# A change to a kernel

A Trainium2 kernel in raw Bass. Each change is traced through the code before it is run; then its result is given, and at the end why.

## The inputs

From the reference program:

~~~python
D_MODEL = 1024
BATCH = 1
SEQ = 512
DEPTH = 2
MEM_LEN = 256
EPS = 1e-6
SSM_HEADS = 16
SSM_HEAD_DIM = 64
D_SSM = SSM_HEADS * SSM_HEAD_DIM
SSM_GROUPS = 4
SSM_STATE = 128
SSM_CONV = 4
SSM_CHUNK = 128
CONV_CH = D_SSM + 2 * SSM_GROUPS * SSM_STATE
MLA_HEADS = 16
QK_NOPE = 64
QK_ROPE = 32
V_DIM = 64
Q_LORA = 384
KV_LORA = 256
D_ATTN = MLA_HEADS * V_DIM
ROPE_THETA = 10000.0
Q_BLOCK = 128
D_MIX = D_SSM + D_ATTN
_O1 = D_SSM
_O2 = _O1 + CONV_CH
_O3 = _O2 + SSM_HEADS
_O4 = _O3 + Q_LORA
_O5 = _O4 + KV_LORA
D_IN = _O5 + QK_ROPE
IN_SPLITS = (_O1, _O2, _O3, _O4, _O5)
MEM_HEADS = 4
MEM_HEAD_DIM = D_MODEL // MEM_HEADS
D_FF = 2816
FFN_CONV = 3
CTX_LEN = 256
GRID_W = 64
N_MIXERS = 3
HEAD_DIM = 64
N_HEADS = D_MODEL // HEAD_DIM
N_KV_HEADS = max(1, N_HEADS // 4)
NA_WIN_H = 8
NA_WIN_W = 16
NA_QCOLS = 16
NA_KCOLS = NA_QCOLS + NA_WIN_W
SWA_RADIUS = 128
D_FF_2 = ((8 * D_MODEL // 3 + 127) // 128) * 128
CONV_W = 3
RMS_EPS = 1e-6
NEG_INF = -1e30
def setup_inputs(seed=0):
    out = dict(first_inputs(seed))
    for name, value in second_inputs(seed + 1).items():
        if name != "x":
            out[name + "_2"] = value
    return out
def setup_inputs(seed=0):
    import zlib
    import numpy as np
    out = dict(_drawn_inputs(seed))
    spreads = {}
    factors = {'ssm_norm': 3.758,
     'q_norm': 4.401,
     'attn_out_norm': 3.351,
     'norm_mem_q': 8.0,
     'norm_mem_kv': 8.0,
     'norm_ffn': 3.464,
     'ffn_conv_b': 3.363,
     'g_attn_2': 8.0,
     'g_ffn_2': 6.501,
     'na_g_q_2': 8.0,
     'na_g_k_2': 8.0,
     'na_rpb_2': 6.698,
     'swa_g_q_2': 8.0,
     'swa_g_k_2': 8.0,
     'swa_sink_2': 8.0,
     'ffn_conv_b_2': 6.983}
    for name, (base, spread) in spreads.items():
        noise = np.random.default_rng([zlib.crc32(name.encode()), seed]).standard_normal(out[name].shape)
        drawn = base * np.exp(spread * noise) if base else spread * noise
        out[name] = jnp.asarray(drawn.astype(out[name].dtype))
    for name, factor in factors.items():
        out[name] = (out[name] * factor).astype(out[name].dtype)
    return out
~~~

## The kernel

This version passes the check below. Parts that the changes do not touch are left out, as marked.

~~~python
from contextlib import ExitStack
import numpy as np
import concourse.bass as bass
from concourse import mybir
F32 = mybir.dt.float32
F32R = mybir.dt.float32r
I32 = mybir.dt.int32
ALU = mybir.AluOpType
ACT = mybir.ActivationFunctionType
AX = mybir.AxisListType
P = 128
SEQ, CTX, DM = 512, 256, 1024
LAYERS = 2
KD = DM // P
QB = SEQ // P
EPS = 1e-6
SSM_HEADS, SSM_DIM, GROUPS, STATE = 16, 64, 4, 128
PER_GROUP = SSM_HEADS // GROUPS
# ... lines 19 to 21 left out
QL, KVL = 384 // P, 256 // P
MLA_HEADS, PAIRS = 16, 8
# ... lines 24 to 27 left out
HEADS, HD, KV_HEADS = 16, 64, 4
KV_CHUNKS = KV_HEADS * HD // P
GRID_W, WIN_H, WIN_W = 64, 8, 16
# ... lines 31 to 33 left out
TILE = 1024
# ... lines 35 to 62 left out
        self.tile0, self.split0, self.chunk0, self.n_m, self.n_k = tile0, split0, chunk0, n_m, abs(n_k)
        self.split = key[0] not in WHOLE
        self.per_m = -(-n_k // 8) if n_k else 1
        self.tiles = n_m * self.per_m if n_k >= 0 else 2 * self.n_k // 2
        self.done = tile0 + self.tiles
        self.pairs = n_k < 0
        self.bank = KV_CHUNKS if key == ("kc", 1) else 0
        self.used, self.used0 = ("tile_used", split0) if self.split else ("raw_used", tile0)
def place_linears():
    at, tile, split, chunk = {}, 0, 0, 0
    for key, n_m, n_k in linears():
        lin = at[key] = Linear(key, tile, split, chunk, n_m, n_k)
# ... lines 75 to 78 left out
        lin.freed = chunk
    return at, tile
def columns():
    at, n = {}, 0
    def add(name, k):
        nonlocal n
        at[name] = n
# ... lines 86 to 105 left out
def build(nc, a_stream, a_x, a_mem, a_ctx, a_pos, a_cols, a_const, a_bias, a_mod, a_out):
    L, n_tiles = place_linears()
    COL, n_cols = columns()
    with ExitStack() as stack:
# ... lines 110 to 135 left out
        cols = sb("cols", [P, n_cols])
# ... lines 137 to 142 left out
        top2 = sb("top2", [P, 2, 2])
# ... lines 144 to 146 left out
        esink = sb("esink", [P, 2, 2])
# ... lines 148 to 160 left out
        ps = stack.enter_context(nc.psum_tensor("ps", [P, 8, 512], F32))
# ... lines 162 to 173 left out
        def col(key, i=0):
# ... lines 175 to 228 left out
        k2 = cut(4096, KD, SEQ + CTX)
# ... lines 230 to 233 left out
        na_prob = [quarters[:, 2 * s:2 * s + 2, :].rearrange("p a b -> p (a b)") for s in range(2)]
        na_probT = [cut(20480 + 1024 * s, 1024) for s in range(2)]
# ... lines 236 to 238 left out
        S = {}
        for name in ("mem_in", "pos_in", "cols_in", "const_in", "tables_in", "ctx_in", "stored", "tile_used", "lin_free",
# ... lines 241 to 243 left out
                     "mla_inv", "mla_pn", "sc_done", "biased", "max_raw", "nm_ready", "p_done", "ri_ready", "pn_done", "pt_done",
                     "pt_ready", "pv_done", "dt_a", "dt_d", "tcol", "xs_t", "xd_evac", "xd2_ready", "b_t", "b_evac", "cb_done",
                     "cb_evac", "csb_done", "rows_split", "out_rows", "out_scaled", "part_out", "z_high", "z_rest", "ecs_ready", "anti_added", "e_ready", "prev_first", "m_ready", "st_done", "prev_step",
# ... lines 247 to 253 stand in the diff
        mod_landed = [sem(f"mod_landed{i}") for i in range(MOD_TILES)]
        x_in = [sem(f"x_in{k}") for k in range(KD)]
        def wait(eng, name, value):
            if not isinstance(value, int) or value > 0:
                eng.wait_ge(S[name] if isinstance(name, str) else name, value)
# ... lines 259 to 269 left out
        class Norm:
# ... lines 271 to 301 left out
            def ready(self, k):
# ... lines 303 to 306 left out
        def pre_high_act(act, pre, ready, chunks):
            for k in chunks:
                for name, value in ready(k):
                    wait(act, name, value)
                act.activation(pre.high[k], x[:, k, :], ACT.Identity, scale=pre.gain_of(k)).then_inc(S["pre_high"], 1)
        def pre_rest_dve(dve, pre, chunks):
            for k in chunks:
                dve.wait_ge(S["pre_high"], pre.at + k + 1)
                dve.scalar_tensor_tensor(out=pre.rest[k], in0=x[:, k, :], scalar=pre.gain_of(k), in1=pre.high[k].bitcast(F32),
                                         op0=ALU.mult, op1=ALU.subtract).then_inc(S["pre_rest"], 1)
        def pre_scale_dve(dve, pre, lin, nm, to, name):
            dve.tensor_copy(rstd[:, :], nm.rows()).then_inc(S["pre_rows"], 1)
# ... lines 319 to 322 left out
        def squares_act(act, nm, src, ready, chunks=None, before={}):
# ... lines 324 to 344 left out
        def norm_pe(pe, nm, only=None):
            wait(pe, "std_ready", nm.i)
            wait(pe, "var_ready", nm.exact0)
            parts = [(std[:, :nm.w], "sq_added", nm.add0 + nm.adds)] if nm.adds else []
# ... lines 349 to 416 left out
        def scale_dve(dve, nm, src, gain_of, dst, chunks=None, ready=lambda k: ()):
# ... lines 418 to 536 left out
        def rests(eng, lin, also=None, twins=False):
# ... lines 538 to 550 left out
        def highs(act, lin, then={}, made=0):
# ... lines 552 to 559 left out
        def banks_of(lin, n_tok=4):
# ... lines 561 to 602 left out
        def linear_pe(pe, lin, rhs, width, ready=lambda k: (), hook=None, midway=None, after=None, finish=True, head=1, twin=None, pre=None, between={}, banks=None, made=0):
# ... lines 604 to 606 left out
            def chunk(i, j):
                first = isinstance(i, int) and i == 0 and j == 0
# ... lines 609 to 615 left out
                for k in range(lin.n_k):
# ... lines 617 to 619 left out
                    if first:
                        for name, value in ready(k):
                            wait(pe, name, value)
# ... lines 623 to 638 left out
            def step(i, js):
                for j in js:
                    first = isinstance(i, int) and i == 0
# ... lines 642 to 660 left out
        def hooks(**at):
            def hook(i, j, u=4):
# ... lines 663 to 665 left out
        def linear_each(eng, lin, op, half=None, tail=False, head=1, ahead=0):
# ... lines 667 to 669 left out
            def chunk(i, j):
# ... lines 671 to 677 left out
                elif half:
                    half(eng, lin, i, j + 2)
                op(i, j, i * u + j)
            if lin.n_m >= u:
                def step(i):
                    for j in range(u):
                        chunk(i, j)
# ... lines 685 to 691 stand in the diff
                if t_in == 0 and after is None:
                    wait(pe, "lin_free", lin.chunk0)
                slot_at = (lin.tile0 + t) % 2
                pe.wait_ge(S["raw_half"], lin.split0 + t + 1)
                for kk in range(per):
                    if kk == per // 2:
                        pe.wait_ge(S["raw_used"], lin.tile0 + t + 1)
                    k = t_in * per + kk
                    part = slice(kk * width, (kk + 1) * width)
                    for name, value in ready(k) if t < KD // per else ():
# ... lines 702 to 709 stand in the diff
                        pe.matmul(out, x_h, w_rest[:, slot_at, part], start=False, stop=False)
                        mm = pe.matmul(out, x_r, w_high[:, slot_at, part], start=False, stop=k == KD - 1)
                    if kk == per // 2 - 1:
                        mm.then_inc(S["tile_half"], 1)
# ... lines 714 to 720 stand in the diff
                if t in then:
                    then[t]()
# ... lines 723 to 729 stand in the diff
                        act.activation(dst(t // per), ps[:, at:at + n_tok, :width], ACT.Copy).then_inc(S["lin_free"], 1)
        class Pass:
            def __init__(self, n, u0, units):
                self.n, self.u0, self.units = n, u0, units
                self.scores, self.turned = (4 * 512, 5 * 512), (6 * 512, 7 * 512)
# ... lines 735 to 743 left out
        def heads_of(a):
            return slice(a * HD, (a + 1) * HD)
        def att_pe(pe, A, p, half, par, first, last, fill={}):
            def scores(un, u0, n):
                wait(pe, "p_done", u0 + (n - 1))
                for name, value in un.get("ready", ()):
                    wait(pe, name, value)
                for (lo, hi) in un["keys"]:
                    for c, (q_op, k_op) in enumerate(un["qk"]):
                        mm = pe.matmul(psf[:, A.scores[n % 2] + lo:A.scores[n % 2] + hi], q_op, k_op(lo, hi),
                                       start=c == 0, stop=c == len(un["qk"]) - 1)
                mm.then_inc(S["sc_done"], 1)
            def turn(un, u0, n):
                if "pn" in un:
                    pe.wait_ge(S["pn_done"], un["pn"])
                else:
                    pe.wait_ge(S["p_done"], u0 + (n + 1))
# ... lines 761 to 765 left out
            def values(un, u0, n):
                pe.wait_ge(S["pt_ready"], u0 + (n + 1))
                for name, value in un.get("o_free", ()):
                    wait(pe, name, value)
# ... lines 770 to 796 left out
        def att_dve(dve, A, p, half, par, first, last, then={}):
# ... lines 798 to 826 left out
        def att_act(act, A, p, half, par, first, last, then={}):
# ... lines 828 to 854 left out
        MLA_UNITS, MEM_UNITS, NA_UNITS, SWA_UNITS = 2 * QB, MEM_HEADS * QB, QB + CTX // P, QB
        per_layer = PAIRS * MLA_UNITS + MEM_UNITS
        U_MLA = [l * per_layer for l in range(LAYERS)]
        U_MEM = [l * per_layer + PAIRS * MLA_UNITS for l in range(LAYERS)]
        U_NA = LAYERS * per_layer
# ... lines 860 to 863 left out
        INV_NA = LAYERS * MEM_UNITS
        INV_SWA = INV_NA + PAIRS * NA_UNITS
        inv_wide = cut(22528, 2, P)
# ... lines 867 to 883 left out
        lat_high, lat_rest = lat_spaces[:QL + KVL], lat_spaces[QL + KVL:]
        mw_space = hc_parts[:, 0:6, :].rearrange("p a b -> p (a b)")
        SECTIONS = [(0, QL * P), (QL * P, 2 * QL * P), (2 * QL * P, (2 * QL + KVL) * P)]
        mw_high = [mw_space[:, 0:QL * P], mw_space[:, 2 * QL * P:3 * QL * P], rstd_parts[:, 0:KVL * P]]
        mw_rest = [mw_space[:, QL * P:2 * QL * P], mw_space[:, 3 * QL * P:4 * QL * P], rstd_parts[:, KVL * P:2 * KVL * P]]
# ... lines 889 to 971 left out
            def scores(un):
                wait(pe, "p_done", un.at - 2 if un.u >= 3 else first)
                if un.b == 0:
                    pe.wait_ge(S["q_evac"], un.head + 1)
                    pe.wait_ge(S["k_evac"], un.pair + 1)
                s = 2 * un.par + un.a
                pe.matmul(un.scores, qT[:, s, un.b * P:un.w], kT[:, s, 0:un.w], start=True, stop=True).then_inc(S["sc_done"], 1)
# ... lines 979 to 1144 left out
                pool.tensor_tensor(lat_rest[k], small[:, k, :], lat_high[k].bitcast(F32), ALU.subtract).then_inc(S["lat_rest"], 1)
# ... lines 1146 to 1509 left out
        at = 0
# ... lines 1511 to 1515 left out
        for key in (("up2", 0), ("upc", 0), ("up2", 1)):
            TAPS_AT[key] = at
            at += (FTAPS - 2) * 2 * FF
        def taps_dve(dve, lin, base0, taps0, width, taps, then=None, half=None, head=1):
# ... lines 1520 to 1535 left out
        def up_act(act, lin, key_w, key_b, base_tap, pair0, width, down, then=None, head=1, pre=None):
# ... lines 1537 to 1557 left out
        def up_pool(pool, lin, pair0, width, down, split=True, then=None, head=1, ahead=0):
# ... lines 1559 to 1582 left out
        D_AT, at = {}, 0
        for key in (("down", 0), ("down", 1), ("down2", 0), ("downc", 0), ("down2", 1)):
# ... lines 1585 to 1587 left out
        def down_pe(pe, key, width, ready, hook={}, last_bank=()):
# ... lines 1589 to 1612 left out
        def down_tiles(lin, eng, body, used=True):
# ... lines 1614 to 1630 left out
        def down_act(act, key, pair0, width, then={}, inputs_first=False):
# ... lines 1632 to 1641 left out
        def down_dve(dve, key, to, width, gate=None, then={}, split=False, first={}):
# ... lines 1643 to 1666 left out
        def down_pool(pool, key, then={}, inputs=None):
# ... lines 1668 to 1676 left out
        OC_BANKS = [0, 1, 2, 3, 5, 6, 7, 3]
        def residual_dve(dve, lin, to, width, gate=None, then=None, half=None, banks=None):
# ... lines 1679 to 1773 left out
        def copy_act(act, lin, to, width, func=ACT.Copy, scale=1.0, then={}, skip=0):
# ... lines 1775 to 1792 left out
        def out_pe(pe, l, hook={}):
# ... lines 1794 to 1825 left out
        def out_residual_dve(dve, l, to, tiles, then={}):
# ... lines 1827 to 1832 left out
                dve.tensor_tensor(to[:, m, :], to[:, m, :], ps[:, m % 4, :], ALU.add).then_inc(S["lin_free" if scan else "part_out"], 1)
# ... lines 1834 to 1851 left out
        def mem_pass(l):
            def units(p, half, par):
                out = []
                for hd in range(MEM_HEADS):
                    for b in range(QB):
                        qs = slice(b * P, (b + 1) * P)
                        out.append(dict(
                            w=MEM, keys=[(0, MEM)], add=[], pn=l * MEM_UNITS + hd * QB + b + 1,
                            ready=[("lin_free", L["mq", l].chunk0 + 2 if b == 0 else L["mq", l].freed)] if hd == 0 and b < 2 else [],
# ... lines 1861 to 1881 left out
        N = []
        for l in range(LAYERS):
            N.append(dict(mix=Norm(KD, SEQ, DM, True, bank=5, tail=4 if l else 0, turned=4), q=Norm(QL, SEQ, QL * P, True, halves=False),
                          kv=Norm(KVL, SEQ, KVL * P, True, bank=5, halves=False),
# ... lines 1886 to 1902 left out
        QK_AT, at = {}, 0
        for key in (("qc", 0), ("kc", 0), ("q", 0), ("k", 0), ("q", 1), ("k", 1), ("kc", 1)):
# ... lines 1905 to 1912 left out
        def qk_pe(pe, key, rhs, width, ready=lambda k: (), also=None, after=None, midway=None, finish=True):
            q0 = QK_AT[key]
            def hook(i, j):
# ... lines 1916 to 1929 left out
        def qk_act(act, key, width, scaled, behind_first=None):
            q0 = QK_AT[key]
            scale, bias = (1.0, "hd_eps") if scaled else (1.0 / HD, "eps")
            def op(i, j, m):
                if not (isinstance(i, int) and i == 0):
                    act.wait_ge(S["qsq_mm"], q0 + i * 4 + (j - 3))
                ins = act.activation(sq[:, j, :width], ps[:, L[key].bank + j, :width], ACT.Square)
                if key[1] == 0:
                    ins = act.activation(conv_parts[:, j, :width], ps[:, L[key].bank + j, :width], ACT.Square)
# ... lines 1939 to 1946 left out
        def qk_dve(dve, key, width, dst, gain_of, then=None, squares=False):
# ... lines 1948 to 1950 left out
            def op(i, j, m):
                dve.wait_ge(S["lin_free"], L[key].chunk0 + m)
# ... lines 1953 to 1966 left out
        class Duo:
            def __init__(self, u0, inv0, blocks, prob, probT, evac, ready, turn_ready, value_ready={}, last_probT=None):
                self.u0, self.inv0, self.blocks, self.evac = u0, inv0, blocks, evac
                self.last_probT = last_probT
                self.prob, self.probT, self.ready, self.turn_ready, self.value_ready = prob, probT, ready, turn_ready, value_ready
                self.units = []
                for n, block in enumerate(blocks):
                    for heads in [(0, 1)] if block.w <= 512 else [(0,), (1,)]:
                        self.units.append(Unit(n, block, heads, len(self.units)))
            def block_done(self, n):
                un = self.units[n]
                return un.block if un.heads[-1] == 1 else None
            def scores(self, n):
                un, at = self.units[n], n % 2 * 1024
                return psf[:, at:at + un.step * len(un.heads)].rearrange("p (a k) -> p a k", a=len(un.heads))[:, :, 0:un.w]
            def turned(self, n):
                un = self.units[n]
                return psf[:, TURNED:TURNED + un.step * len(un.heads)].rearrange("p (a k) -> p a k", a=len(un.heads))[:, :, 0:un.w]
            def turned_to(self, n):
                return self.cut(self.last_probT if self.last_probT and n >= len(self.units) - LAST_UNITS else self.probT, n)
            def cut(self, tiles, n):
                un = self.units[n]
                return tiles[n % len(tiles)][:, 0:un.step * len(un.heads)].rearrange("p (a k) -> p a k", a=len(un.heads))[:, :, 0:un.w]
# ... lines 1990 to 1998 left out
        def early_output(pe, lin, rhs, ready):
            def products(m, *chunks):
                t = lin.tile0 + m
                for k in chunks:
# ... lines 2003 to 2006 left out
                    pe.wait_ge(S["o_rest"], ready(k))
                    block = slice(k * P, (k + 1) * P)
                    mm = three(pe, ps[:, lin.bank + m, :], w_high[:, t % 2, block], w_rest[:, t % 2, block], *rhs(k), k == 0, k == KD - 1)
                    if k == 3:
                        mm.then_inc(S["tile_half"], 1)
                    elif k == KD - 1:
                        mm.then_inc(S["tile_used"], 1)
            def behind():
                products(1, *range(KD - 1))
# ... lines 2016 to 2031 stand in the diff
                un = D.units[n]
                for i in range(len(un.heads)):
# ... lines 2034 to 2036 left out
            def spread(n):
# ... lines 2038 to 2040 left out
                pe.wait_ge(S["inv_wide"], D.inv0 - INV_NA + v + 1)
                wait(pe, "inv_row", D.inv0 - INV_NA + v)
                pe.transpose(psf[:, INVERSE:INVERSE + P], inv_wide[:, v % 2, :], ident).then_inc(S["inv_spread"], 1)
            def values(n):
# ... lines 2045 to 2052 left out
                for b in range(block.w // P):
                    for a in range(2):
                        pT = D.turned_to(n)[:, a, :] if block.w <= 512 else D.turned_to(n - 1 + a)[:, 0, :]
                        mm = pe.matmul(psf[heads_of(a), VALUES:VALUES + P], block.v(b, a), pT[:, b * P:(b + 1) * P],
# ... lines 2057 to 2075 stand in the diff
            values(N - 2)
            fill[1]()
            spread(N - 1)
            values(N - 1)
            fill[2]()
        def duo_exps_act(act, D, n):
            un = D.units[n]
            act.wait_ge(S["nm_ready"], D.u0 + n + 1)
            wait(act, "pt_done", D.u0 + n - 1)
            wait(act, "ri_ready", D.inv0 + un.block - 1)
            for i, a in enumerate(un.heads):
                ins = act.activation(D.cut(D.prob, n)[:, i, :], D.scores(n)[:, i, :], ACT.Exp, bias=top2[:, un.block % 2, a:a + 1],
                                     accum_out=sum2[:, un.block % 2, a:a + 1])
            ins.then_inc(S["p_done"], 1)
        def duo_copy_act(act, D, n):
# ... lines 2091 to 2093 left out
            act.activation(D.turned_to(n), D.turned(n), ACT.Copy).then_inc(S["pt_ready"], 1)
        def duo_inverse_dve(dve, D, v):
            wait(dve, "inv_wide", D.inv0 - INV_NA + v - 1)
            dve.reciprocal(inv2[:, v % 2, :], sum2[:, v % 2, :]).then_inc(S["ri_ready"], 1)
        def duo_wide_pool(pool, D, v):
            pool.wait_ge(S["ri_ready"], D.inv0 + v + 1)
            wait(pool, "inv_spread", D.inv0 - INV_NA + v - 1)
            pool.tensor_copy(inv_wide[:, v % 2, :].rearrange("p (a d) -> p a d", a=2),
                             inv2[:, v % 2, :].unsqueeze(2).to_broadcast([P, 2, HD])).then_inc(S["inv_wide"], 1)
# ... lines 2103 to 2119 left out
        def na_blocks():
            out = []
            for p in range(PAIRS):
                cols_of = lambda a, p=p: slice(p * P + a * HD, p * P + (a + 1) * HD)
                def values(b, cols_of=cols_of):
                    def of_(kb, a):
                        if kb >= 2:
                            return v2[:, QB + kb - 2, cols_of(a)]
                        if b in (0, 3):
                            return v2[:, (0 if b == 0 else 2) + kb, cols_of(a)]
                        return v2_shifted[:, b - 1 + kb, cols_of(a)]
                    return of_
                lat, con = {}, []
                for b in range(QB):
                    q = lambda hs, p=p, b=b: q2[hs, p, b * P:(b + 1) * P]
                    k = [(0, 512, NA_AT[b])] if NA_AT[b] + NA_KEYS == SEQ else [(0, NA_KEYS, NA_AT[b]), (NA_KEYS, NA_KEYS + CTX, SEQ)]
                    to = by_columns(h[:, p, :], True)[:, :, 2 * b:2 * b + 2, :]
                    lat[b] = Block(p, (p, p), NA_KEYS + CTX, q, k, values(b), to, lambda v: v.rearrange("p (g r c) -> p r g c", g=2, c=STRIPE),
                                   [(0, NA_KEYS, bias_of[p % 2][:, :, b, :])])
                for b in range(CTX // P):
                    q = lambda hs, p=p, b=b: qc2[hs, p, b * P:(b + 1) * P]
                    con.append(Block(p, (p, p), CTX, q, [(0, CTX, SEQ)], lambda kb, a, cols_of=cols_of: v2[:, QB + kb, cols_of(a)],
# ... lines 2142 to 2149 stand in the diff
            for a in range(2):
                pool.dma_start(bias_of[p % 2][:, a, :, :], a_bias[2 * p + a]).then_inc(bias_in[p % 2], 16)
        def na_pool(pool):
            pool.wait_ge(S["tile_used"], L["v", 0].split0 + L["v", 0].tiles)
            def shift(half, lower):
                cs = slice(half * 512, half * 512 + 512)
                if lower:
                    pool.tensor_copy(v2_shifted[64:P, :, cs], v2[0:64, 1:4, cs]).then_inc(S["shifted"], 1)
                else:
                    pool.tensor_copy(v2_shifted[0:64, :, cs], v2[64:P, 0:3, cs]).then_inc(S["shifted"], 1)
            for half in range(2):
                pool.wait_ge(S["lin_free"], L["v", 0].chunk0 + half + 1)
# ... lines 2162 to 2165 left out
            for v in range(blocks):
                if v <= 2:
                    pool.wait_ge(S["shifted"], 2 + v)
# ... lines 2169 to 2176 left out
                if v == blocks - LAST_UNITS:
                    pool.wait_ge(S["pv_done"], U_NA + blocks - LAST_UNITS)
# ... lines 2179 to 2181 left out
        def na_dve(dve):
            added = [0]
            def top(n):
                un = NA.units[n]
                dve.wait_ge(S["sc_done"], U_NA + n + 1)
                for lo, hi, bias in un.of.add:
                    dve.wait_ge(bias_in[un.of.p % 2], 32 * (un.of.p // 2 + 1))
                    part = NA.scores(n)[:, :, lo:hi]
                    dve.tensor_tensor(part, part, bias, ALU.add).then_inc(S["biased"], 1)
                    added[0] += 1
                    dve.wait_ge(S["biased"], B_NA + added[0])
                dve.tensor_reduce(top2[:, un.block % 2, un.c], NA.scores(n), AX.X, ALU.max, negate=True).then_inc(S["nm_ready"], 1)
            def inverse(v):
                dve.wait_ge(S["p_done"], U_NA + v + 1)
# ... lines 2196 to 2199 left out
            N = len(NA.units)
            for n in range(N + 3):
# ... lines 2202 to 2208 left out
                if p and at in (4, 5) and n < N:
# ... lines 2210 to 2212 left out
        def na_act(act):
            def high_of_pair(p, context):
                to, of_ = (oc_high, hc) if context else (o_high, h)
# ... lines 2216 to 2223 stand in the diff
                p, at = divmod(n, NA_UNITS)
                if p and at in (3, 4) and n < N:
                    high_of_pair(p - 1, at == 4)
                if n == N - LAST_UNITS:
# ... lines 2228 to 2230 left out
        ROT0 = KD + KV_CHUNKS
        def rope2_chunk(m):
            return q2[:, m, :] if m < KD else k2[:, m - KD, 0:SEQ]
        def rope2_pe(pe, m):
            pe.wait_ge(S["lin_free"], L["q", 1].chunk0 + m + 1 if m < KD else L["k", 1].chunk0 + m - KD + 1)
            wait(pe, "rot_sin", m - 1)
            pe.matmul(ps[:, 6 + m % 2, :], K("rot"), rope2_chunk(m), start=True, stop=True).then_inc(S["rot_mm"], 1)
        def rope2_dve(dve, m):
            dve.wait_ge(S["rot_mm"], m + 1)
            wait(dve, "roped", m - 3)
# ... lines 2241 to 2243 left out
            dve.tensor_tensor(rope2_chunk(m), rope2_chunk(m), conv[:, m % 4, :], ALU.add).then_inc(S["roped"], 1)
# ... lines 2245 to 2247 left out
        def key_slots(kv):
            own, turned = kv // 2, KV_CHUNKS + kv // 2
            return (own, turned) if kv % 2 == 0 else (turned, own)
        def turn_keys_pool(pool):
            pool.wait_ge(S["raw_used"], L["v", 1].done)
            for c in range(KV_CHUNKS):
# ... lines 2254 to 2262 stand in the diff
                kv = p // 2
                for b in range(QB):
# ... lines 2265 to 2272 left out
                    def values(kb, a, kv=kv, lo_b=lo_b, win=win):
                        return v2_swa[:, lo_b + kb if kb * P < win else QB + kb - win // P, kv * HD:(kv + 1) * HD]
                    qs = slice(b * P, (b + 1) * P)
# ... lines 2276 to 2282 stand in the diff
            for v in range(blocks):
                duo_wide_pool(pool, SWA, v)
                early_rest_pool(pool, L["o", 1], v - (blocks - SWA_UNITS))
        def swa_pe(pe):
            duo_pe(pe, SWA, early_output(pe, L["o", 1], pair_of(of(o_high), HP), lambda k: O_SWA + k + 1))
        def swa_dve(dve):
            added = [0]
            def top(n):
                un, c = SWA.units[n], SWA.units[n].c
                at, v = 2 * un.of.p, un.block % 2
                dve.wait_ge(S["sc_done"], U_SWA + n + 1)
                for lo, hi, mask in un.of.add:
                    part = SWA.scores(n)[:, :, lo:hi]
                    dve.tensor_tensor(part, part, mask.unsqueeze(1).to_broadcast([P, len(un.heads), P]), ALU.add).then_inc(S["biased"], 1)
                    added[0] += 1
                dve.wait_ge(S["biased"], B_SWA + added[0])
                dve.tensor_reduce(raw2[:, v, c], SWA.scores(n), AX.X, ALU.max, negate=True).then_inc(S["max_raw"], 1)
                dve.wait_ge(S["max_raw"], n + 1)
                dve.tensor_tensor(top2[:, v, c], raw2[:, v, c], nsink[:, at + c.start:at + c.stop], ALU.min).then_inc(S["nm_ready"], 1)
            def inverse(n):
# ... lines 2303 to 2305 left out
                dve.wait_ge(S["p_done"], U_SWA + n + 1)
                dve.wait_ge(S["sink_exp"], n + 1)
                dve.tensor_tensor(sum2[:, v % 2, :], sum2[:, v % 2, :], esink[:, v % 2, :], ALU.add).then_inc(S["sum_ready"], 1)
# ... lines 2309 to 2316 left out
            N, per = len(SWA.units), len(SWA.units) // PAIRS
            for n in range(N + 3):
                if n < N:
# ... lines 2320 to 2322 left out
                if 1 <= n <= N:
                    inverse(n - 1)
# ... lines 2325 to 2342 stand in the diff
                    high_of_pair(n // per - 1)
                if n == N - LAST_UNITS:
                    first_high(act, L["o", 1])
            high_of_pair(PAIRS - 1)
        def of(t, w=None):
# ... lines 2348 to 2350 left out
        def tokens_of(high_of, rest_of):
            def lhs(k, tok):
                at = slice(tok * P, (tok + 1) * P)
                return high_of(k)[:, at], rest_of(k)[:, at]
            return lhs
        X, H, HC, CX, MH = of(x), of(h), of(hc), of(ctx), of(m_h)
        HP, HCP = of(h_parts), of(hc_parts)
# ... lines 2358 to 2360 left out
        def freed(lin):
# ... lines 2362 to 2401 left out
        block = stack.enter_context(nc.Block())
# ... lines 2403 to 2418 left out
        def _(pe):
            pe.wait_ge(S["const_in"], 16)
            for l in range(LAYERS):
# ... lines 2422 to 2429 left out
                else:
                    def mix_sums():
                        pe.wait_ge(S["lin_free"], L["down", l - 1].freed)
# ... lines 2433 to 2451 left out
                hook = mod_down_pe(pe, l)
                if l == LAYERS - 1:
                    def context():
                        pe.wait_ge(S["lin_free"], L["down", l].chunk0 + 4)
# ... lines 2456 to 2461 left out
            for l in range(LAYERS):
                n = N2[l]
                v_w = 512 if l == 0 else KV_HEADS * HD
                if l == 0:
                    lat, con = rest_of(rest_na), rest_of(rest_na_ctx)
                    rows_pe(pe, L["vc", l], tokens_of(HCP, con), CTX // P, v_w, n["ac"].split,
                            {0: lambda: norm_pe(pe, final, range(4, KD)), 1: lambda: (spread_pe(pe, final), spread_pe(pe, n["a"]))},
                            after={bank: halves_done for bank in range(4)})
                    pe.wait_ge(S["blocks_ready"], 2)
                    sums = qk_pe(pe, ("qc", l), pair_of(HCP, con), CTX, after=banks_of(L["vc", l], CTX // P), finish=False)
                    sums = qk_pe(pe, ("kc", l), pair_of(HCP, con), CTX, after=banks_of(L["qc", l]), midway=sums, finish=False)
# ... lines 2473 to 2480 stand in the diff
                              hook=hooks(c0=lambda: norm_pe(pe, n["f"])), after=banks_of(L["o", l]), banks=OC_BANKS)
                    linear_pe(pe, L["up2", l], pair_of(HP, rest_of(rest_ffn)), SEQ, n["f"].split,
                              after={b: L["oc", l].chunk0 + KD - OC_BANKS[::-1].index(b) for b in range(4)})
                    down_pe(pe, ("down2", l), SEQ, lambda half: [("std_ready", n["fc"].i + 1)] if half else [],
                            {6: lambda: norm_pe(pe, n["fc"])})
                    linear_pe(pe, L["upc", l], pair_of(HCP, rest_of(rest_ctx)), CTX, n["fc"].split, head=NEXT,
                              after={m: L["down2", l].chunk0 + 4 for m in range(4)},
                              hook=hooks(c9=lambda: norm_pe(pe, N2[1]["a"]), c11=lambda: spread_pe(pe, N2[1]["a"])))
                    down_pe(pe, ("downc", l), CTX, lambda half: N2[1]["a"].ready(KD - 1) if half else [])
                else:
                    def rotate(first):
                        return lambda m: rope2_pe(pe, first + m - 2) if 0 <= first + m - 2 < ROT0 else None
                    lat, con = rest_of(rest_ffn), rest_of(rest_ctx)
                    def context_sums():
                        pe.wait_ge(S["lin_free"], L["downc", 0].freed)
                        norm_pe(pe, n["ac"])
                    sums = qk_pe(pe, ("q", l), pair_of(HP, lat), SEQ, n["a"].split, after={m: L["downc", 0].chunk0 + 4 for m in range(4)},
                                 midway=(6, context_sums), also=rotate(0), finish=False)
                    sums = qk_pe(pe, ("k", l), pair_of(HP, lat), SEQ, after=banks_of(L["q", l]), midway=sums, also=rotate(KD), finish=False)
                    sums = qk_pe(pe, ("kc", l), pair_of(HCP, con), CTX, n["ac"].split, also=rotate(ROT0),
# ... lines 2501 to 2507 stand in the diff
                    spread_pe(pe, n["f"], 3)
                    linear_pe(pe, L["up2", l], pair_of(HP, rest_of(rest_ffn)), SEQ, twin=n["f"])
                    down_pe(pe, ("down2", l), SEQ, lambda half: ())
        @block.vector
        def _(dve):
            for l in range(LAYERS):
                n = N[l]
# ... lines 2515 to 2582 left out
            dve.tensor_scalar(nsink[:, :], cols[:, COL["sink"]:COL["sink"] + HEADS], -1.0, None, ALU.mult).then_inc(S["nsink_ready"], 1)
            for l in range(LAYERS):
                n = N2[l]
                if l == 0:
                    def end(k):
# ... lines 2588 to 2623 left out
        def _(act):
# ... lines 2625 to 2726 left out
            for l in range(LAYERS):
                n = N2[l]
                v_w = 512 if l == 0 else KV_HEADS * HD
                v_to = v2 if l == 0 else v2_swa
                context_to = lambda half: v_to[:, QB:, half * v_w:(half + 1) * v_w]
                latents_to = lambda half: v_to[:, 0:QB, half * v_w:(half + 1) * v_w]
                if l == 0:
                    def tops(*chunks):
                        return lambda: high_act(act, n["a"], HP, shift_of(l, SH1, 0), moved, chunks)
                    rows_act(act, L["vc", l], CTX // P, v_w, context_to, {
                        0: lambda: (root_act(act, final), root_act(act, n["a"])), 1: tops(0), 2: tops(1), 3: tops(2), 4: tops(3), 5: tops(4, 5),
                        6: tops(6), 7: tops(7)})
                    act.wait_ge(S["rest_ready"], n["a"].half0 + KD)
                    qk_act(act, ("qc", l), CTX, True)
# ... lines 2741 to 2747 stand in the diff
                    then[0] = lambda: root_act(act, n["f"])
                    highs(act, L["oc", l], then)
                    high_act(act, n["f"], HP, shift_of(l, SH2, 0), chunks=[KD - 1])
                    act.wait_ge(S["rest_ready"], n["f"].half0 + KD)
                    up_act(act, L["up2", l], ("f2conv_w", l), ("f2conv_b", l), 1, PAIR0["up2", l], SEQ, ("down2", l))
                    then = {2 + q: lambda q=q: squares_act(act, n["fc"], CX, freed(L["oc", l]), [2 * q, 2 * q + 1]) for q in range(4)}
# ... lines 2754 to 2760 left out
                    squares_act(act, N2[1]["ac"], CX, freed(L["downc", l]), range(4, KD))
                    root_act(act, N2[1]["ac"])
                    high_act(act, N2[1]["ac"], HCP, shift_of(1, SH1, 1), chunks=range(0, 5))
                else:
                    qk_act(act, ("q", l), SEQ, True, lambda: high_act(act, N2[1]["ac"], HCP, shift_of(1, SH1, 1), chunks=range(5, KD)))
# ... lines 2766 to 2772 stand in the diff
                    high_act(act, n["f"], HP, shift_of(l, SH2, 0))
                    up_act(act, L["up2", l], ("f2conv_w", l), ("f2conv_b", l), 1, PAIR0["up2", l], SEQ, ("down2", l))
                    down_act(act, ("down2", l), PAIR0["up2", l], SEQ)
            for k in range(KD):
                for name, value in freed(L["down2", LAYERS - 1])(k):
                    wait(act, name, value)
# ... lines 2779 to 2781 left out
        def _(pool):
# ... lines 2783 to 2785 left out
            def na_first_bias(i, j):
                if (i, j) == (1, 0):
                    pool.wait_ge(S["lin_free"], L["k", 0].freed)
# ... lines 2789 to 2839 left out
def tiles_of(w):
    k, m = w.shape
    nk, nm = k // P, m // P
    per = -(-nk // 8)
# ... lines 2844 to 2846 left out
def row_tiles_of(w):
    k, m = w.shape
    width = min(512, m)
    per = TILE // width
# ... lines 2851 to 2854 left out
def pack_stream(a):
# ... lines 2856 to 2860 left out
    half, rot = ROPE // 2, np.r_[ROPE // 2:ROPE, 0:ROPE // 2]
# ... lines 2862 to 2889 left out
    for l in range(LAYERS):
        w = (a["na_w_qkv_2"] if l == 0 else a["swa_w_qkv_2"])[0]
        kv = HEADS * HD if l == 0 else KV_HEADS * HD
# ... lines 2893 to 2896 left out
        for key in ("k", "kc"):
            put((key, l), tiles_of(k))
        for key in ("v", "vc"):
# ... lines 2900 to 2912 left out
    at, n = columns()
# ... lines 2914 to 2919 left out
        for key, name in (("norm_mix", "norm_mix"), ("conv_w", "ssm_conv_w"), ("conv_b", "ssm_conv_b"), ("ssm_norm", "ssm_norm"),
                          ("q_norm", "q_norm"), ("kv_norm", "kv_norm"), ("attn_norm", "attn_out_norm"), ("mq_norm", "norm_mem_q"),
                          ("mkv_norm", "norm_mem_kv"), ("ffn_norm", "norm_ffn"), ("b_mod", "b_mod_2"), ("g_attn", "g_attn_2"),
                          ("g_ffn", "g_ffn_2")):
# ... lines 2924 to 2957 left out
    half = HD // 2
# ... lines 2959 to 2978 left out
        first = np.clip(col[q] - WIN_W // 2, 0, GRID_W - WIN_W)[:, None]
# ... lines 2980 to 3009 left out
~~~

## The check

Each version is built for the chip and then run in the instruction-level simulator with its race detector on. The run must end, and the outputs must be finite and agree with the reference within bounds. A version can fail by a data race, a semaphore race, a deadlock, NaN or inf, wrong values, a read of memory that it has not written, or a refusal by the build. The simulator fills memory that was never written with NaN and refuses most reads of bytes that still belong to an earlier tile.

## Change 1, to the kernel above

~~~diff
--- before.py
+++ after.py
@@ -247,7 +247,7 @@
                      "cs_ready", "y_done", "y_evac", "yz_ready", "cond_ready", "mod_step", "mod_turned", "mod_folded", "mod_summed",
                      "mod_ready", "gain_ready", "qsq_ready", "qsq_split", "qsq_mm", "blocks_ready", "qstd_ready", "qrstd_ready", "rot_mm",
                      "rot_cos", "rot_sin", "roped", "shifted", "inv_wide", "inv_spread", "inv_row", "sink_exp", "sum_ready", "mo_evac", "na_evac", "swa_evac", "o_high", "o_rest", "mo_high",
-                     "k_proj", "lat_high", "lat_rest", "mw_high", "mw_rest", "k_turned", "pre_high", "pre_rest", "pre_rows", "pre_scaled", "nsink_ready"):
+                     "k_proj", "lat_high", "lat_rest", "mw_high", "mw_rest", "k_turned", "v_part", "pre_high", "pre_rest", "pre_rows", "pre_scaled", "nsink_ready"):
             S[name] = sem(name)
         landed = [sem(f"landed{i}") for i in range(RING)]
         bias_in = [sem(f"bias_in{i}") for i in range(2)]
@@ -685,7 +685,7 @@
                 repeat(eng, lin.n_m // u, step, tail, head)
             for j in range(lin.n_m % u):
                 chunk(lin.n_m // u, j)
-        def rows_pe(pe, lin, lhs, n_tok, width, ready=lambda k: (), hook={}, after=None, bank=0):
+        def rows_pe(pe, lin, lhs, n_tok, width, ready=lambda k: (), hook={}, after=None, bank=0, banks=None, again={}):
             per = TILE // width
             for t in range(lin.tiles):
                 half, t_in = divmod(t, KD // per)
@@ -702,8 +702,10 @@
                         wait(pe, name, value)
                     for tok in range(n_tok):
                         x_h, x_r = lhs(k, tok)
-                        at = (bank + half * n_tok + tok) % 8
-                        if k == 0 and after:
+                        at = banks[half * n_tok + tok] if banks else (bank + half * n_tok + tok) % 8
+                        if k == 0 and (half, tok) in again:
+                            wait(pe, *again[half, tok])
+                        elif k == 0 and after:
                             wait(pe, "lin_free", after.get(at, lin.chunk0))
                         out = ps[:, at, :width]
                         pe.matmul(out, x_h, w_high[:, slot_at, part], start=k == 0, stop=False)
@@ -714,7 +716,7 @@
                 mm.then_inc(S["tile_used"], 1)
                 if t in hook:
                     hook[t]()
-        def rows_act(act, lin, n_tok, width, dst, then={}, bank=0):
+        def rows_act(act, lin, n_tok, width, dst, then={}, bank=0, parts={}):
             per = KD * width // TILE
             for t in range(lin.tiles):
                 high(act, lin, 0, t + 2)
@@ -723,7 +725,13 @@
                 if t % per == per - 1:
                     act.wait_ge(S["tile_used"], lin.split0 + t + 1)
                     at = (bank + t // per * n_tok) % 8
-                    if at + n_tok > 8:
+                    if t // per in parts:
+                        for n, (first, lo, hi) in enumerate(parts[t // per]):
+                            ins = act.activation(dst(t // per)[:, lo:hi, :], ps[:, first:first + hi - lo, :width], ACT.Copy)
+                            if n == 0:
+                                ins.then_inc(S["v_part"], 1)
+                        ins.then_inc(S["lin_free"], 1)
+                    elif at + n_tok > 8:
                         act.activation(dst(t // per)[:, 0:8 - at, :], ps[:, at:8, :width], ACT.Copy)
                         act.activation(dst(t // per)[:, 8 - at:n_tok, :], ps[:, 0:at + n_tok - 8, :width], ACT.Copy).then_inc(S["lin_free"], 1)
                     else:
@@ -2016,16 +2024,18 @@
                 products(0, KD - 1)
                 products(1, KD - 1)
             return [lambda: products(0, 0, 1, 2), lambda: products(0, 3, 4, 5, 6), behind]
+        def duo_scores_pe(pe, D, n):
+            un = D.units[n]
+            for name, value in D.ready[n] if n < len(D.ready) else ():
+                wait(pe, name, value)
+            wait(pe, "p_done", D.u0 + n - 1)
+            for lo, hi, key in un.of.k:
+                for i, a in enumerate(un.heads):
+                    for at, end in ((lo, hi),) if hi <= 512 or lo >= 512 else ((lo, 512), (512, hi)):
+                        mm = pe.matmul(D.scores(n)[:, i, at:end], un.of.q(heads_of(a)), k2[heads_of(a), un.of.kv[a], key + at - lo:key + end - lo],
+                                       start=True, stop=True)
+            mm.then_inc(S["sc_done"], 1)
         def duo_pe(pe, D, fill):
-            def scores(n):
-                un = D.units[n]
-                wait(pe, "p_done", D.u0 + n - 1)
-                for lo, hi, key in un.of.k:
-                    for i, a in enumerate(un.heads):
-                        for at, end in ((lo, hi),) if hi <= 512 or lo >= 512 else ((lo, 512), (512, hi)):
-                            mm = pe.matmul(D.scores(n)[:, i, at:end], un.of.q(heads_of(a)), k2[heads_of(a), un.of.kv[a], key + at - lo:key + end - lo],
-                                           start=True, stop=True)
-                mm.then_inc(S["sc_done"], 1)
             def turn(n):
                 pe.wait_ge(S["p_done"], D.u0 + n + 1)
                 wait(pe, "pt_ready", D.u0 + n)
@@ -2057,19 +2067,15 @@
                                        start=b == 0, stop=b == block.w // P - 1)
                 mm.then_inc(S["pv_done"], 1)
             N = len(D.units)
-            for name, value in D.ready:
-                wait(pe, name, value)
-            scores(0)
-            for name, value in D.turn_ready:
-                wait(pe, name, value)
-            scores(1)
             for n in range(N):
                 if n >= 2:
                     values(n - 2)
                 if n + 2 < N:
-                    scores(n + 2)
+                    duo_scores_pe(pe, D, n + 2)
                 if n == N - 1:
                     fill[0]()
+                for name, value in D.turn_ready[n] if n < len(D.turn_ready) else ():
+                    wait(pe, name, value)
                 turn(n)
                 if n >= 1:
                     spread(n - 1)
@@ -2142,8 +2148,8 @@
                                      hc[:, p, b * P:(b + 1) * P]))
                 out += [lat[0], lat[3]] + con + [lat[1], lat[2]] if p == 0 else [lat[0], lat[3], lat[1], lat[2]] + con
             return out
-        NA = Duo(U_NA, INV_NA, na_blocks(), na_prob, na_probT, "na_evac", [("lin_free", L["v", 0].chunk0 + 1)],
-                 [("lin_free", L["v", 0].freed)], {4: ("shifted", 4)},
+        NA = Duo(U_NA, INV_NA, na_blocks(), na_prob, na_probT, "na_evac", [[("lin_free", L["v", 0].chunk0 + 1)]],
+                 [[("v_part", 2)], [("lin_free", L["v", 0].freed)]], {4: ("shifted", 4)},
                  [sq[:, 2 * s:2 * s + 2, :].rearrange("p a b -> p (a b)") for s in range(2)])
         NA.v0 = U_NA
         def na_bias(pool, p):
@@ -2216,8 +2222,8 @@
                 done = (4, 6) if p else (6, 4)
                 o_high_act(act, O_NA + p * 2 + context, "na_evac", p * NA_UNITS + done[context], to[:, p, :], of_[:, p, :])
             N = len(NA.units)
-            for n in range(N + 1):
-                if n < N:
+            for n in range(1, N + 1):
+                if 2 <= n < N:
                     duo_exps_act(act, NA, n)
                 if n > 0:
                     duo_copy_act(act, NA, n - 1)
@@ -2254,9 +2260,10 @@
                 pool.wait_ge(S["roped"], KD + c + 1)
                 pool.wait_ge(S["lin_free"], L["kc", 1].chunk0 + c + 1)
                 wait(pool, "k_turned", 2 * c)
+                pool.tensor_copy(k2[HD:P, KV_CHUNKS + c, :], k2[0:HD, c, :]).then_inc(S["k_turned"], 1)
+                pool.wait_ge(S["k_turned"], 2 * c + 1)
                 pool.tensor_copy(k2[0:HD, KV_CHUNKS + c, :], k2[HD:P, c, :]).then_inc(S["k_turned"], 1)
-                pool.wait_ge(S["k_turned"], 2 * c + 1)
-                pool.tensor_copy(k2[HD:P, KV_CHUNKS + c, :], k2[0:HD, c, :]).then_inc(S["k_turned"], 1)
+            pool.wait_ge(S["k_turned"], 2 * KV_CHUNKS)
         def swa_blocks():
             out = []
             for p in range(PAIRS):
@@ -2276,7 +2283,8 @@
                     out.append(Block(p, key_slots(kv), win + CTX, lambda hs, p=p, qs=qs: q2[hs, p, qs], k, values, h[:, p, qs], add=add))
             return out
         SWA = Duo(U_SWA, INV_SWA, swa_blocks(), swa_prob, swa_probT, "swa_evac",
-                  [("lin_free", L["vc", 1].freed), ("roped", ROT0), ("k_turned", 2 * KV_CHUNKS)], [("lin_free", L["v", 1].freed)])
+                  [([("lin_free", L["vc", 1].freed), ("roped", ROT0)] if u == 0 else []) + ([("k_turned", u // 12 + 1)] if u % 12 == 0 else [])
+                   for u in range(PAIRS * 6)], [[("v_part", 3)], [("lin_free", L["v", 1].freed)]])
         SWA.v0 = U_SWA
         def swa_pool(pool):
             blocks = len(SWA.blocks)
@@ -2325,18 +2333,23 @@
                 if n % per == 4 and n > per:
                     rest_of_pair(n // per - 1)
             rest_of_pair(PAIRS - 1)
+        def swa_exps_act(act, n):
+            un = SWA.units[n]
+            duo_exps_act(act, SWA, n)
+            for a in un.heads:
+                ins = act.activation(esink[:, un.block % 2, a:a + 1], cols[:, COL["sink"] + 2 * un.of.p + a:COL["sink"] + 2 * un.of.p + a + 1],
+                                     ACT.Exp, bias=top2[:, un.block % 2, a:a + 1])
+            ins.then_inc(S["sink_exp"], 1)
+        def swa_firsts_act(act):
+            swa_exps_act(act, 0)
+            swa_exps_act(act, 1)
         def swa_act(act):
             def high_of_pair(p):
                 o_high_act(act, O_SWA + p, "swa_evac", (p + 1) * SWA_UNITS, o_high[:, p, :], h[:, p, :])
             N, per = len(SWA.units), len(SWA.units) // PAIRS
-            for n in range(N + 1):
-                if n < N:
-                    un = SWA.units[n]
-                    duo_exps_act(act, SWA, n)
-                    for a in un.heads:
-                        ins = act.activation(esink[:, un.block % 2, a:a + 1], cols[:, COL["sink"] + 2 * un.of.p + a:COL["sink"] + 2 * un.of.p + a + 1],
-                                             ACT.Exp, bias=top2[:, un.block % 2, a:a + 1])
-                    ins.then_inc(S["sink_exp"], 1)
+            for n in range(1, N + 1):
+                if 2 <= n < N:
+                    swa_exps_act(act, n)
                 if n > 0:
                     duo_copy_act(act, SWA, n - 1)
                 if n % per == 3 and n > per:
@@ -2473,8 +2486,13 @@
                     sums = qk_pe(pe, ("q", l), pair_of(HP, lat), SEQ, n["a"].split, after=banks_of(L["kc", l]), midway=(7, sums[1]), finish=False)
                     sums = qk_pe(pe, ("k", l), pair_of(HP, lat), SEQ, after=banks_of(L["q", l]), midway=(7, sums[1]), finish=False)
                     k_free = L["k", l].chunk0
-                    rows_pe(pe, L["v", l], tokens_of(HP, lat), QB, v_w, hook={0: sums[1]}, bank=6,
-                            after={6: k_free + 4, 7: k_free + 4, 0: k_free + 5, 1: k_free + 6, **{bank: L["k", l].freed for bank in range(2, 6)}})
+                    def first_scores():
+                        pe.wait_ge(S["lin_free"], L["k", l].freed)
+                        duo_scores_pe(pe, NA, 0)
+                        duo_scores_pe(pe, NA, 1)
+                    rows_pe(pe, L["v", l], tokens_of(HP, lat), QB, v_w, hook={0: sums[1], L["v", l].tiles - 2: first_scores},
+                            after={6: k_free + 4, 7: k_free + 4, 0: k_free + 5, 1: k_free + 6, 4: L["k", l].freed, 5: L["k", l].freed},
+                            banks=[6, 7, 0, 1, 4, 5, 6, 7], again={(1, 2): ("v_part", 1)})
                     na_pe(pe)
                     linear_pe(pe, L["o", l], pair_of(of(o_high), HP), SEQ, made=2)
                     linear_pe(pe, L["oc", l], pair_of(of(oc_high), HCP), CTX, lambda k: [("o_rest", O_NA + 2 * k + 2)],
@@ -2501,7 +2519,11 @@
                                  after={m: L["q", l].chunk0 + 4 + L["kc", l].bank + m + 1 for m in range(KV_CHUNKS)}, midway=(7, sums[1]), finish=False)
                     rows_pe(pe, L["vc", l], tokens_of(HCP, con), CTX // P, v_w, hook={0: sums[1]}, after={m: L["k", l].freed for m in range(CTX // P)})
                     pe.wait_ge(S["rot_sin"], ROT0)
-                    rows_pe(pe, L["v", l], tokens_of(HP, lat), QB, v_w, after={4 + m: L["kc", l].freed for m in range(QB)}, bank=4)
+                    def first_scores():
+                        duo_scores_pe(pe, SWA, 0)
+                        duo_scores_pe(pe, SWA, 1)
+                    rows_pe(pe, L["v", l], tokens_of(HP, lat), QB, v_w, hook={0: first_scores},
+                            after={4 + m: L["kc", l].freed for m in range(QB)}, bank=4)
                     swa_pe(pe)
                     linear_pe(pe, L["o", l], pair_of(of(o_high), HP), SEQ, made=2)
                     norm_pe(pe, n["f"])
@@ -2741,7 +2763,9 @@
                     qk_act(act, ("kc", l), CTX, False)
                     qk_act(act, ("q", l), SEQ, True)
                     qk_act(act, ("k", l), SEQ, False)
-                    rows_act(act, L["v", l], QB, v_w, latents_to, {3: lambda: act.wait_ge(S["lin_free"], L["k", l].freed)}, bank=6)
+                    rows_act(act, L["v", l], QB, v_w, latents_to, {3: lambda: act.wait_ge(S["lin_free"], L["k", l].freed),
+                                                                                L["v", l].tiles - 2: lambda: (duo_exps_act(act, NA, 0), duo_exps_act(act, NA, 1))},
+                             parts={0: [(6, 0, 2), (0, 2, 4)], 1: [(5, 1, 3), (4, 0, 1), (7, 3, 4)]})
                     na_act(act)
                     highs(act, L["o", l], {k: lambda k=k: squares_act(act, n["f"], X, freed(L["o", l]), [k]) for k in range(KD)})
                     then = {1 + k: lambda k=k: high_act(act, n["f"], HP, shift_of(l, SH2, 0), chunks=[k]) for k in range(KD - 1)}
@@ -2766,7 +2790,7 @@
                     qk_act(act, ("k", l), SEQ, False)
                     qk_act(act, ("kc", l), CTX, False)
                     rows_act(act, L["vc", l], CTX // P, v_w, context_to, {L["vc", l].tiles - 1: lambda: act.wait_ge(S["lin_free"], L["kc", l].freed)})
-                    rows_act(act, L["v", l], QB, v_w, latents_to, bank=4)
+                    rows_act(act, L["v", l], QB, v_w, latents_to, {0: lambda: swa_firsts_act(act)}, parts={0: [(5, 1, 3), (4, 0, 1), (7, 3, 4)]})
                     swa_act(act)
                     highs(act, L["o", l], {k: lambda k=k: squares_act(act, n["f"], X, freed(L["o", l]), [k]) for k in range(KD)})
                     root_act(act, n["f"])
~~~

### Trace

1. Hunks in order.
 - Semaphore `v_part` is added.
 - `rows_pe` gains `banks` and `again`. PSUM bank choice and the k == 0 wait change.
 - `rows_act` gains `parts`, which splits the evacuation copies and increments `v_part`, then `lin_free`.
 - `duo_scores_pe` leaves `duo_pe`, with per-unit `D.ready[n]`. The opening `scores(0)`, `scores(1)` and their waits go, and `turn_ready` becomes per unit.
 - `NA` gets nested lists, with `("v_part", 2)` before turn 0.
 - `na_act` starts at n = 1 and skips exps 0 and 1.
 - `turn_keys_pool` swaps the two copies of each c and adds a final wait.
 - `SWA` waits `k_turned` 1, 2, 3, 4 at units 0, 12, 24, 36, and `v_part` 3 before turn 0.
 - `swa_exps_act` and `swa_firsts_act` are split out of `swa_act`.
 - PE and ACT calls for `("v", 0)` and `("v", 1)` run the first two scores and exps inside the row product.

2. Banks of `v` layer 0 on PE. Width is 512, so per = 2 and KD // per = 4 tiles per half, 8 tiles in all. Half 0 takes banks 6, 7, 0, 1 and half 1 takes 4, 5, 6, 7. Is bank 6 overwritten before half 0 is read? At t = 4, k = 0, tok = 2, `again[(1, 2)]` waits `v_part >= 1`. ACT increments that on the copy `(6, 0, 2)`, which reads banks 6 and 7. Tok 3 (bank 7) has only `lin_free >= k_free + 4`, but it follows tok 2 on the same PE queue, so the wait already passed guards it too. Banks 4 and 5 wait for `L["k", 0].freed`, as those banks did before. Closed.

3. Does that wait deadlock? ACT reaches the copy at t = 3, after `tile_used` for tile 3, which PE increments before tile 4. At t = 3 ACT also waits `lin_free >= k.freed`. The k sums that this needs were issued by PE in hook 0. The high of tile 5 precedes the copy. No cycle.

4. Token mapping in `parts`. Half 0: `(6,0,2)` sends banks 6, 7 to tokens 0, 1, and `(0,2,4)` sends banks 0, 1 to tokens 2, 3. Half 1: `(5,1,3)` sends banks 5, 6 to tokens 1, 2; `(4,0,1)` bank 4 to token 0; `(7,3,4)` bank 7 to token 3. This matches `banks`. Layer 1 has width 256, two tiles, bank = 4, so tokens 0 to 3 sit in 4 to 7 and the same list fits. There t = 1 gives `t // per` = 0, which is in `parts`. Each first copy takes `v_part` and each last takes `lin_free`, so no instruction gets both. The middle copy has no increment. The Trainium skill (ScalarE queue, PSUM page) states a strict FIFO for ScalarE, and `lin_free` sits on the later copy, the same form as the wrapped pair in the old branch.

5. `v_part` totals: 1, 2 in layer 0, 3 in layer 1. The waits are 1, 2 and 3, and ACT is the only incrementer. No ambiguous wait.

6. First scores of NA, in the hook after tile 6. The 8 by 64 grid with key stripes of 32 columns gives 256 keys plus 256 context, so w = 512 with both heads in one unit. Unit 0 writes banks 0, 1; unit 1 writes banks 2, 3. Banks 0, 1 held half 0 of v: `D.ready[0]` waits `lin_free >= v.chunk0 + 1`, incremented by the copy that reads banks 0, 1. Banks 2, 3 held k chunks: `pe.wait_ge(S["lin_free"], L["k", l].freed)` covers them, and v no longer uses them. The same waits cover q2 and k2. The accumulations left open in banks 4 to 7 are in other banks, so `start=True` of the scores does not clear their bits; the zero region is one bank.

7. ACT at t = 6 runs exps 0 and 1. Could tile 7 starve? In the loop `high(act, lin, 0, t + 2)` made tile 7 at t = 5. Exp 0 waits `nm_ready`, from DVE `top(0)`, from `sc_done`, issued by PE before tile 7, and from the bias DMA that Pool issues at (1, 0) after `k.freed`. `pt_done` and `ri_ready` limits for n = 0, 1 lie at or below the previous pass's totals. PE's scores wait `p_done` only to `U_NA - 1` and `U_NA`. Everything advances. DVE's code directly before `na_dve` is left out.

8. `duo_pe` after that. n = 0: `scores(2)` into banks 0, 1 waits `p_done >= U_NA + 1`. Then `v_part >= 2`, then `turn(0)`. Banks 5 and 6 are empty then, but 4 and 7 perhaps not. Which banks does `TURNED` name? Its value is left out. With w = 512 and two heads it spans two banks; starting at bank 5 it is covered, at bank 4 it would not be. The printed lines do not show it. The copy order 5, 6 first, then 4 and 7, agrees with bank 5 as the start. `turn(1)` and `spread(0)` come after `lin_free >= v.freed`, so banks 4 and 7 are free for `INVERSE` and for `VALUES` at n = 2. v2 is complete by then as well.

9. `na_act` order. Old: exp 0, exp 1, copy 0, exp 2, copy 1. New: exps 0 and 1 at t = 6, then n = 1 gives copy 0 and n = 2 gives exp 2, copy 1. The side actions need p >= 1 or n near N. Identical per buffer.

10. Buffers written earlier: exp 0 and 1 write `na_prob` in `quarters` while PE may still read `h_parts` and `rest_na` for tile 7. Do they alias? The allocations and the `rest_na` list are left out. The k square sums were issued before `sc_done`, and PE matmuls complete in order, so their operands are finished. Likewise `swa_prob` against `rest_ffn` is not printed. No printed line shows an overlap.

11. Layer 1 on PE: hook 0 after tile 0 of v. Scores use banks 0 to 3 and v uses 4 to 7. `lin_free >= vc.freed` covers vc's banks 0, 1, and ACT waited `kc.freed` before vc's last copy, which covers kc's banks 2, 3. `roped >= ROT0` covers q2 and k2.

12. Does `k_turned >= 1` close a cycle? Pool first waits `raw_used >= L["v", 1].done`, both v tiles converted. Tile 1 of v shares a slot with vc tile 1, and its high comes at vc's t = 1, ahead of v's t = 0. So Pool does not need PE past v tile 0. `roped` and kc's `lin_free` come from work before v. No cycle.

13. Turned halves by count. kv = p // 2, two pairs of 6 units, 12 units each. kv 0: `key_slots` (0, 2), head 1 reads k2[64:128, 2], now the first copy, count 1. kv 1: (2, 0), head 0 reads k2[0:64, 2], the second copy, count 2. kv 2: (1, 3) needs the third; kv 3: (3, 1) the fourth. Units 0, 12, 24, 36 wait 1, 2, 3, 4. While kv 0 reads rows 64 to 127 of slot 2, Pool writes rows 0 to 63, which is disjoint. Full match.

14. ACT at layer 1, t = 0: `swa_firsts_act` waits `nm_ready` for units 0 and 1, from DVE after `sc_done`. PE's tile 1 needs only conversions already made. The loop from n = 1 then keeps the earlier order, and `sink_exp` still counts one per unit.

15. Forecast. Counts, bank reuse and the chains in both layers close. The riskiest new access is `turn(0)` beside half-evacuated v banks, guarded by `("v_part", 2)` on the copy of banks 5 and 6. The residue is the hidden values of `TURNED`, `quarters` and `swa_prob`. A pass is the likelier outcome, with a data race as the alternative.

Verdict before the run: it passes the check (chance of passing: 79 in 100).

### Result

The version passed the check. It also gave the right result on a Trainium2 chip.

## Why change 1 passed

A near version failed with a data race:

~~~text
RaceCondition: Serialization hazard (Pool instruction with Q7 core 0 reading SBUF partitions 64-79 then Pool instruction with Q7 core 4 reading SBUF partitions 64-79): the earlier instruction is Pool instruction #1294 and engine Pool is only synchronized with Pool instructions through #1293 when the current instruction issues; two Q7 cores both reading, or both writing, the same 16 SBUF partitions at the same time can corrupt data and hang the Pool engine (seen on trn2 hardware). Make the Pool engine wait for the earlier instruction's completion before it issues the current one.
Earlier instruction:
[cut]
~~~

From that version to this one:

~~~diff
--- before.py
+++ after.py
@@ -2264,4 +2264,5 @@
                 pool.wait_ge(S["k_turned"], 2 * c + 1)
                 pool.tensor_copy(k2[0:HD, KV_CHUNKS + c, :], k2[HD:P, c, :]).then_inc(S["k_turned"], 1)
+            pool.wait_ge(S["k_turned"], 2 * KV_CHUNKS)
         def swa_blocks():
             out = []
~~~

The place that breaks most easily is the end of `turn_keys_pool`. The swapped loop now ends with `pool.tensor_copy(k2[0:HD, KV_CHUNKS + c, :], k2[HD:P, c, :])`, whose input starts at partition 64. In a Pool compute instruction the cores are counted from the operand's start partition, so core 0 reads partitions 64-79. A following Pool instruction that starts at partition 0 reads 64-79 with core 4. The message states the rule: two Q7 cores must not both read, or both write, the same 16 partitions at once, and Pool must wait for the earlier completion before issuing the next.

Inside the loop, `wait(pool, "k_turned", 2 * c)` and `pool.wait_ge(S["k_turned"], 2 * c + 1)` separate each copy from the next. Only the last copy has no successor wait in the loop. The added `pool.wait_ge(S["k_turned"], 2 * KV_CHUNKS)` supplies it, and that one line is the whole difference from the near version.

Its message fits this pair: the earlier Pool instruction #1294 reads 64-79 with core 0, and Pool is synchronised only through #1293. The later instruction is cut from the message; it is likely the first `tensor_copy` of `duo_wide_pool`, which reads `inv2` over all P partitions. The version with the line passed in the simulator and gave the right result on the chip.

The trace in hindsight. The forecast was right, but the trace did not close the risk that the near version shows. Step 1 lists the final wait; steps 12 and 13 trace the Pool loop for cycles, counts and PE reads against Pool writes, and no step asks what the wait orders.

Step 13 recounts correctly: units 0, 12, 24, 36 need `k_turned` 1, 2, 3, 4. Step 14's "`sink_exp` still counts one per unit" holds.

Step 15 ranks the risk wrongly with "The riskiest new access is `turn(0)`": the near version broke at Pool's last turned copy, which its residue does not list.

Steps 8 and 10 rested on left-out values (`TURNED`, `quarters`, `swa_prob`), and step 6 inferred w = 512 although `NA_KEYS` is left out; the printed `(0, 512, NA_AT[b])` in `na_blocks` agrees with it. The pass settles the doubts of steps 8 and 10 for the simulator's race check; the right chip result adds no proof of ordering.

To carry over. When a change reorders Pool copies that start at different partitions, map Q7 cores from each operand's start partition and check that Pool waits for the last copy before its next instruction, including the one after the loop.
